# Re-pacing of the background adaptive-modulation steps inside the attention phase (V projection loop and first head pair)

A Trainium2 kernel in Tile, reviewed for correctness before it was run.

## The reference

~~~python
import jax, jax.numpy as jnp
from jax import lax
import numpy as np
D_MODEL = 1024
BATCH = 1
SEQ = 512
DEPTH = 2
CHUNK = 64
N_MIXERS = 2
N_SB_LAYERS = (DEPTH + 1) // 2
N_TM_LAYERS = DEPTH // 2
SB_HEADS = 16
SB_HEAD_DIM = D_MODEL // SB_HEADS
SB_QBLOCK = 128
TM_CHUNK = 128
TM_GROUPS = 8
TM_GROUP_DIM = D_MODEL // TM_GROUPS
D_FF = -(-8 * D_MODEL // (3 * 256)) * 256
EPS = 1e-6
kernel_name = "hybrid_stickbreak_tokenmlp_swiglu"
def rms_norm(x, g):
    xf = x.astype(jnp.float32)
    y = xf * lax.rsqrt(jnp.mean(xf * xf, axis=-1, keepdims=True) + EPS)
    return (y * g.astype(jnp.float32)).astype(x.dtype)
def layer_norm(x, g):
    xf = x.astype(jnp.float32)
    mu = jnp.mean(xf, axis=-1, keepdims=True)
    xc = xf - mu
    y = xc * lax.rsqrt(jnp.mean(xc * xc, axis=-1, keepdims=True) + EPS)
    return (y * g.astype(jnp.float32)).astype(x.dtype)
def ada_modulation(c, w, b):
    m = jax.nn.silu(c) @ w + b
    shift, scale, gate = jnp.split(m, 3, axis=-1)
    return shift[:, None, :], scale[:, None, :], gate[:, None, :]
def stick_breaking_attention(q, k, v):
    S = q.shape[2]
    scale = SB_HEAD_DIM ** -0.5
    outs = []
    for qb in range(S // SB_QBLOCK):
        q0 = qb * SB_QBLOCK
        kend = q0 + SB_QBLOCK
        z = jnp.einsum('bhtd,bhsd->bhts', q[:, :, q0:kend], k[:, :, :kend]).astype(jnp.float32) * scale
        t_idx = q0 + jnp.arange(SB_QBLOCK)[:, None]
        s_idx = jnp.arange(kend)[None, :]
        before = s_idx < t_idx
        log_beta = jax.nn.log_sigmoid(z)
        log_1m = jnp.where(before, jax.nn.log_sigmoid(-z), 0.0)
        later = lax.cumsum(log_1m, axis=3, reverse=True) - log_1m
        a = jnp.where(before, jnp.exp(log_beta + later), 0.0)
        outs.append(jnp.einsum('bhts,bhsd->bhtd', a.astype(v.dtype), v[:, :, :kend]))
    return jnp.concatenate(outs, axis=2)
def stick_breaking_mixer(h, w_qkv, w_o):
    B, S, D = h.shape
    qkv = (h @ w_qkv).reshape(B, S, 3, SB_HEADS, SB_HEAD_DIM)
    q = qkv[:, :, 0].transpose(0, 2, 1, 3)
    k = qkv[:, :, 1].transpose(0, 2, 1, 3)
    v = qkv[:, :, 2].transpose(0, 2, 1, 3)
    o = stick_breaking_attention(q, k, v)
    return o.transpose(0, 2, 1, 3).reshape(B, S, D) @ w_o
def token_mixing_mixer(h, w_in, ln_g, w_s, b_s, w_out):
    B, S, D = h.shape
    uv = jax.nn.gelu(h @ w_in)
    u, v = jnp.split(uv, 2, axis=-1)
    v = layer_norm(v, ln_g)
    n = S // TM_CHUNK
    v = v.reshape(B, n, TM_CHUNK, TM_GROUPS, TM_GROUP_DIM)
    pos = jnp.arange(TM_CHUNK)
    chunk_causal = (pos[:, None] // CHUNK) >= (pos[None, :] // CHUNK)
    ws = jnp.where(chunk_causal[None], w_s, 0.0).astype(v.dtype)
    sv = jnp.einsum('gts,bnsgc->bntgc', ws, v) + b_s.T[None, None, :, :, None]
    y = u * sv.reshape(B, S, D)
    return y @ w_out
def swiglu(h, w_gate, w_up, w_down):
    return (jax.nn.silu(h @ w_gate) * (h @ w_up)) @ w_down
def setup_inputs(seed: int = 0) -> dict:
    key = jax.random.key(seed)
    ks = jax.random.split(key, 24)
    D = D_MODEL
    def nrm(k, shape, s):
        return jax.random.normal(k, shape, jnp.float32) * s
    return {
        "x": nrm(ks[0], (BATCH, SEQ, D), 1.0),
        "c": nrm(ks[1], (BATCH, D), 1.0),
        "mix_ada_w": nrm(ks[2], (DEPTH, D, 3 * D), 0.5 * D ** -0.5),
        "mix_ada_b": nrm(ks[3], (DEPTH, 3 * D), 0.02),
        "mix_pre_g": 1.0 + nrm(ks[4], (DEPTH, D), 0.02),
        "mix_post_g": 1.0 + nrm(ks[5], (DEPTH, D), 0.02),
        "sb_w_qkv": nrm(ks[6], (N_SB_LAYERS, D, 3 * D), D ** -0.5),
        "sb_w_o": nrm(ks[7], (N_SB_LAYERS, D, D), D ** -0.5),
        "tm_w_in": nrm(ks[8], (N_TM_LAYERS, D, 2 * D), D ** -0.5),
        "tm_ln_g": 1.0 + nrm(ks[9], (N_TM_LAYERS, D), 0.02),
        "tm_w_s": nrm(ks[10], (N_TM_LAYERS, TM_GROUPS, TM_CHUNK, TM_CHUNK), TM_CHUNK ** -0.5),
        "tm_b_s": 1.0 + nrm(ks[11], (N_TM_LAYERS, TM_GROUPS, TM_CHUNK), 0.02),
        "tm_w_out": nrm(ks[12], (N_TM_LAYERS, D, D), D ** -0.5),
        "ffn_ada_w": nrm(ks[13], (DEPTH, D, 3 * D), 0.5 * D ** -0.5),
        "ffn_ada_b": nrm(ks[14], (DEPTH, 3 * D), 0.02),
        "ffn_pre_g": 1.0 + nrm(ks[15], (DEPTH, D), 0.02),
        "ffn_post_g": 1.0 + nrm(ks[16], (DEPTH, D), 0.02),
        "ffn_w_gate": nrm(ks[17], (DEPTH, D, D_FF), D ** -0.5),
        "ffn_w_up": nrm(ks[18], (DEPTH, D, D_FF), D ** -0.5),
        "ffn_w_down": nrm(ks[19], (DEPTH, D_FF, D), D_FF ** -0.5),
    }
def reference(x, c, mix_ada_w, mix_ada_b, mix_pre_g, mix_post_g, sb_w_qkv, sb_w_o,
              tm_w_in, tm_ln_g, tm_w_s, tm_b_s, tm_w_out, ffn_ada_w, ffn_ada_b,
              ffn_pre_g, ffn_post_g, ffn_w_gate, ffn_w_up, ffn_w_down):
    for i in range(DEPTH):
        shift, scale, gate = ada_modulation(c, mix_ada_w[i], mix_ada_b[i])
        h = rms_norm(x, mix_pre_g[i]) * (1.0 + scale) + shift
        j = i // N_MIXERS
        if i % N_MIXERS == 0:
            y = stick_breaking_mixer(h, sb_w_qkv[j], sb_w_o[j])
        else:
            y = token_mixing_mixer(h, tm_w_in[j], tm_ln_g[j], tm_w_s[j], tm_b_s[j], tm_w_out[j])
        x = x + gate * rms_norm(y, mix_post_g[i])
        shift, scale, gate = ada_modulation(c, ffn_ada_w[i], ffn_ada_b[i])
        h = rms_norm(x, ffn_pre_g[i]) * (1.0 + scale) + shift
        y = swiglu(h, ffn_w_gate[i], ffn_w_up[i], ffn_w_down[i])
        x = x + gate * rms_norm(y, ffn_post_g[i])
    return x
_drawn_inputs = setup_inputs
def setup_inputs(seed=0):
    import zlib
    import numpy as np
    out = dict(_drawn_inputs(seed))
    spreads = {}
    factors = {'mix_pre_g': 5.84,
     'mix_post_g': 6.536,
     'tm_ln_g': 59.49,
     'tm_b_s': 52.241,
     'ffn_pre_g': 5.039,
     'ffn_post_g': 22.288}
    for name, (base, spread) in spreads.items():
        noise = np.random.default_rng([zlib.crc32(name.encode()), seed]).standard_normal(out[name].shape)
        drawn = base * np.exp(spread * noise) if base else spread * noise
        out[name] = __import__('jax').numpy.asarray(drawn.astype(out[name].dtype))
    for name, factor in factors.items():
        out[name] = (out[name] * factor).astype(out[name].dtype)
    return out
~~~

## The kernel before

This version deadlocked:

~~~text
DeadlockException: Deadlock detected!
Tile wh_315_2065 (needed by I-2067, InstActivation from kernel.py::126) is waiting for a slot of tag 'wh' of pool 'wpool' (bufs=5); all of that tag's slots are held by wh_274_1744, wh_284_1832, wh_295_1934, wh_309_2053, wh_312_2059.
Tile raw_351_2385 (needed by I-2386, InstDMACopy from kernel.py::83) is waiting for a slot of tag 'raw' of pool 'wraw' (bufs=2); all of that tag's slots are held by raw_314_2063, raw_317_2069.
Tile rawy_451_2826 (needed by I-2828, InstDMACopy from kernel.py::83) is waiting for a slot of tag 'raw2' of pool 'wraw2' (bufs=2); all of that tag's slots are held by rawy_437_2797, rawy_439_2801.
Tile y_336_2224 (needed by I-2225, InstMatmult from kernel.py::70) is waiting for a slot of tag 'b' of pool 'psum' (bufs=6); all of that tag's slots are held by av_161_834, av_162_835, tw_159_832, tw_160_833, y_335_2220, z_132_640.
Tile acch_339_2263 (needed by I-2265, InstActivation from kernel.py::88) is waiting for a slot of tag 'acch' of pool 'adas' (bufs=1); all of that tag's slots are held by acch_329_2188.
If the tiles on a line above must be live at the same time, raise bufs= for their tag or give some of them another tag.
  line 1299, in kernel: with tile.TileContext(nc) as tc:
~~~

Parts that the change does not touch are left out, as marked.

~~~python
from contextlib import ExitStack
import numpy as np
import concourse.bass as bass
import concourse.tile as tile
from concourse import mybir
from concourse._compat import with_exitstack
F32 = mybir.dt.float32
F32R = mybir.dt.float32r
AF = mybir.ActivationFunctionType
ALU = mybir.AluOpType
P = 128
T = 512
NT = T // P
D = 1024
KD = D // P
DFF = 2816
KF = DFF // P
NPAIR = 8
EPS = 1e-6
NF = KF // 2
PAIRS = (tuple(range(NF)), (2, 4, 0, 6, 7, 1, 9, 10, 3, 5, 8))
SEVEN = ((2, 4, 6, 7, 9), (2, 4, 6, 7, 9, 10))
NLAST = 3
@with_exitstack
def trunk(ctx: ExitStack, tc: tile.TileContext, A: dict, out: bass.AP):
    nc = tc.nc
    consts = ctx.enter_context(tc.tile_pool(name="consts", bufs=1))
    wraw = ctx.enter_context(tc.tile_pool(name="wraw", bufs=2))
    wpool = ctx.enter_context(tc.tile_pool(name="wpool", bufs=5))
    adas = ctx.enter_context(tc.tile_pool(name="adas", bufs=1))
    npool = ctx.enter_context(tc.tile_pool(name="npool", bufs=2))
    small = ctx.enter_context(tc.tile_pool(name="small", bufs=4))
    s4 = ctx.enter_context(tc.tile_pool(name="s4", bufs=28))
    dram = ctx.enter_context(tc.tile_pool(name="dram", bufs=1, space=bass.MemoryType.DRAM))
    psum = ctx.enter_context(tc.tile_pool(name="psum", bufs=1, space=bass.MemoryType.PSUM))
# ... lines 36 to 41 left out
    def slot(dt, name, a=2, b=512):
        return s4.tile([P, a, b], dt, tag="s4", name=nm(name))
    def bank(name, tag="b"):
        return psum.tile([P, 512], F32, tag=tag, bufs=6 if tag == "b" else 2, name=nm(name))
# ... lines 46 to 62 left out
    def order(b, before):
        tc.add_manual_dep(
# ... lines 65 to 83 left out
    def split(hi, lo, src, hi_dve=False):
        if hi_dve:
            dve.tensor_copy(hi, src)
        else:
            act.activation(hi, src, AF.Copy)
        dve.tensor_tensor(lo, src, hi.bitcast(F32), ALU.subtract)
# ... lines 90 to 96 left out
    def wload():
# ... lines 98 to 101 left out
        raw = wraw.tile([P, a, b], F32, tag="raw", name=nm("raw"))
        load(raw[:], src)
        raws.append(raw)
    def wemit():
# ... lines 106 to 119 left out
        if key[0] == "wqk" and key[1]:
            act.activation(h[:], raw[:], AF.Copy)
            nc.vector.tensor_tensor(l[:], raw[:], h[:].bitcast(F32), ALU.subtract)
            if len(raws) == n + 1 and stream[n + 1][3][0] == "wqk":
                wload()
        else:
            act.activation(h[:], raw[:], AF.Copy)
            last_low[0] = nc.vector.tensor_tensor(l[:], raw[:], h[:].bitcast(F32), ALU.subtract)
        got.append((h, l))
    def wtile(a, b):
        turn[0] = (turn[0] + 1) % sum(c for _, c in wpools)
        pool = wpools[0][0] if turn[0] < wpools[0][1] else wpools[1][0]
        return (
            pool.tile([P, a, b], F32R, tag="wh", name=nm("wh")),
            pool.tile([P, a, b], F32R, tag="wl", name=nm("wl")),
        )
    def block_loads(idx):
        x = wraw.tile([P, KD, P], F32, tag="raw", name=nm("rawx"))
        y = fwork["raw"].tile([P, KD, P], F32, tag="raw2", name=nm("rawy"))
# ... lines 139 to 141 left out
    def blocks(xr, yr):
# ... lines 143 to 145 left out
        b21 = [fp.tile([P, 4, P], F32R, tag=f"b21{i}", name=nm("b21")) for i in range(2)]
        split(b21[0][:], b21[1][:], yr[:, 0:4, :])
        f13 = fp.tile([P, KD, P], F32, tag="f13", name=nm("f13"))
# ... lines 149 to 156 left out
        f24 = fp.tile([P, KD, P], F32, tag="f24", bufs=1, name=nm("f24"))
# ... lines 158 to 167 left out
    def down_blocks(raw):
        h, l = wtile(4, 256)
        split(h[:, 0:3, :], l[:, 0:3, :], raw[:, 0:3, :])
        f = fwork["pool"].tile([P, 4, 256], F32, tag="f24", bufs=1, name=nm("f"))
# ... lines 172 to 178 left out
        W = {n: (h[:, i, :], l[:, i, :]) for i, n in enumerate(("B11", "B21", "B22"))}
# ... lines 180 to 192 left out
    NH = 3
    NU = 5
# ... lines 195 to 228 left out
    st0 = tc.tile_pool(name="st0", bufs=1)
    stp = st0.__enter__()
    def ada0_raw(b, q):
        nk, n = (4, 256) if b < 2 else (2, 512)
        raw = stp.tile([P, nk, n], F32, tag="ra", bufs=8, name=nm("ada0"))
        load(raw[:], A["ada0s"][b, q] if b < 2 else A["ada0p"][b - 2, q])
        return raw
    cT = consts.tile([P, KD], F32, name="cT")
    load(cT[:], A["c"])
    x0, a0 = [], []
    for tt in range(NT):
# ... lines 240 to 242 left out
        if tt == 0:
            identt = consts.tile([P, P], F32, name="identt")
            load(identt[:], A["consts"][:, 0, :])
            cols = consts.tile([P, 4, KD], F32, name="cols")
            load(cols[:], A["cols"])
        elif tt == 3:
            a0.extend(ada0_raw(0, q) for q in range(2))
    wload()
# ... lines 251 to 253 left out
    ones_r = consts.tile([P, P], F32R, name="ones")[:]
    epsb = consts.tile([P, 1], F32, name="epsb")
    dve.memset(epsb[:], EPS)
    oneb = consts.tile([P, 2], F32, name="oneb")
# ... lines 258 to 260 left out
    sc = consts.tile([P, KD], F32, name="sc")
# ... lines 262 to 270 left out
    class Bg:
        def __init__(self, *parts, slots=0, lag=None, gap=2):
            self.slots = slots
            self.lag = slots if lag is None else lag
            self.gap = gap
            self.bank = lambda: bank("adaps", "p")
# ... lines 277 to 280 left out
        def run(self):
            for name, at, s, part in self.parts:
# ... lines 283 to 287 left out
                for k in range(KD + self.lag):
                    if k < KD:
                        if self.slots:
                            raw = slot(F32, "rawada", 1, D)[:, 0, :]
                        else:
                            raw = fwork["raw"].tile([P, D], F32, tag="raw2", name=nm("rawada"))[:]
# ... lines 294 to 298 left out
            for name, at, s, part in self.parts:
                acc = ada[name, at]
                if part:
                    row = A["pre_g"] if part == 1 else A["post_g"]
                    g = slot(F32, "g", 1, D)[:, 0, :]
                    load(g, row[s : s + 1, :].to_broadcast([P, D]))
                for b in range(2):
                    c = slice(b * 512, (b + 1) * 512)
                    h = adas.tile([P, 512], F32R, tag="acch", name=nm("acch"))
                    l = adas.tile([P, 512], F32R, tag="accl", name=nm("accl"))
# ... lines 309 to 314 left out
                    if part == 0:
                        act.activation(acc[:, c], ps[:], AF.Copy)
                    elif part == 1:
                        dve.scalar_tensor_tensor(acc[:, c], ps[:], 1.0, g[:, c], ALU.add, ALU.mult)
                    else:
                        dve.tensor_tensor(acc[:, c], ps[:], g[:, c], ALU.mult)
        def step(self, n=1):
            while n and next(self.gen, self) is not self:
                n -= 1
            return n
    def rms(part, first=None):
        bias = epsb
        if first is not None:
            bias = small.tile([P, 1], F32, tag="ss", name=nm("ss"))
            dve.tensor_scalar(bias[:], first, 1.0 / D, EPS, ALU.mult, ALU.add)
        sd = small.tile([P, 1], F32, tag="sd", name=nm("sd"))
        last_sqrt[0] = act.activation(sd[:], part, AF.Sqrt, bias=bias[:], scale=1.0 / D)
        r = small.tile([P, 1], F32, tag="r", name=nm("r"))
# ... lines 333 to 344 left out
    def boundary(s, tt, y, xin, hT, S, tag):
        halves = [slice(0, 512), slice(512, D)]
        sq = [small.tile([P, 1], F32, tag=f"sq{hf}", name=nm("sq")) for hf in range(2)]
        t = npool.tile([P, D], F32, tag="n", name=nm("t"))
# ... lines 349 to 356 left out
        xd[tt] = dram.tile([P, D], F32, tag=f"x{tt}", bufs=2, name=nm("xd"))
        nc.gpsimd.dma_start(out=xd[tt][:], in_=x)
        sx = small.tile([P, 1], F32, tag="sx", name=nm("sx"))
# ... lines 360 to 382 left out
    def sums(S, tt, a):
        if S is None or tt < 2:
            return
        c = slice((tt - 2) * P, (tt - 1) * P)
# ... lines 387 to 389 left out
        f, g = [npool.tile([P, 2, 4, P], F32, tag="n", name=nm("fs")) for _ in range(2)]
# ... lines 391 to 402 left out
    def x_load(tt):
        t = slot(F32, "x", 1, D)[:, 0, :]
        load(t, xd[tt][:] if tt in xd else A["x"][tt * P : (tt + 1) * P, :])
        return t
    def out_proj(s, nk, get_act, wkey, J, bg, hT, nxt=(), pre=None, S=None, steps=0, bg2=None):
        last = 0 if steps else 3
        mid = min(nk - J, -(-8 * len(bg.parts) // steps) + 1) if steps else None
        yp = None
        y = [[None, None] for _ in range(NT)]
        def step(k, tt, a, w, halves=(0, 1)):
            for hf in halves:
                if k == 0 or k == mid and tt == last:
                    y[tt][hf] = bank("y", "p" if tt == last else "b")
                mm3(
                    y[tt][hf][:],
                    a[0][:, tt * P : (tt + 1) * P], a[1][:, tt * P : (tt + 1) * P],
                    w[0][:, 0, hf * 512 : (hf + 1) * 512],
                    w[1][:, 0, hf * 512 : (hf + 1) * 512],
                    k == 0 or k == mid and tt == last, k == nk - 1 or k + 1 == mid and tt == last,
                )
        npre = 0
# ... lines 424 to 427 left out
        for k in range(nk - J):
            a = get_act(k)
            w = pre["w"][k] if k < npre else wget(wkey(k))
            for tt in range(NT):
                if k >= npre or tt not in pre["y"]:
                    step(k, tt, a, w)
            bg.step(steps)
            if bg2 is not None and mid is not None and k >= mid:
                bg2.step(1)
            if k + 1 == mid:
                yp = slot(F32, "yp")
                for hf in range(2):
                    act.activation(yp[:, hf, :], y[last][hf][:], AF.Copy)
                bg.step(99)
        bg.step(99)
        tail = [
            (k, get_act(k), wget(wkey(k), J + 1 if k == nk - J else 0))
            for k in range(nk - J, nk)
        ]
# ... lines 447 to 449 left out
        for tt in range(NT):
            for hf in range(2):
                for k, a, w in tail:
                    step(k, tt, a, w, (hf,))
            if tt == last and yp is not None:
                for hf in range(2):
                    dve.tensor_tensor(yp[:, hf, :], y[tt][hf][:], yp[:, hf, :], ALU.add)
                y[tt] = [yp[:, hf, :] for hf in range(2)]
            if tt < 2:
                boundary(s, tt, y[tt], xin, hT, S, "p" if last == 0 else "b")
                xs[tt + 2] = x_load(tt + 2)
        evacs, late = [], []
        for n, tt in enumerate((2, 3)):
            if nxt:
                evacs.append(nxt[n]())
            late.append(boundary(s, tt, y[tt], xin, hT, S, "p" if tt == 3 else "b"))
        if nxt:
            evacs.append(nxt[2]())
# ... lines 468 to 473 left out
    def sqrt_table():
        with tc.issue_after(last_act[0].ins):
            nc.scalar.preload_act_table_set("sqrt_and_others")
    bg0, bg = Bg("G0", slots=3, gap=1), Bg("A0", "B0", lag=1, gap=1)
    def ada_step(n=1):
        bg.step(bg0.step(n))
    add = consts.tile([P, KD, 2], F32, name="add")
    dve.tensor_copy(add[:, :, 1], cols[:, 1, :])
    dve.tensor_scalar(add[:, :, 0], cols[:, 0, :], 1.0, None, ALU.add)
    mul = consts.tile([P, KD, 2], F32, name="mul")
# ... lines 484 to 486 left out
    def norm0(tt):
        xt = x0[tt]
        junk = npool.tile([P, D], F32, tag="n", name=nm("junk"))
        sx = small.tile([P, 1], F32, tag="sx", name=nm("sx"))
# ... lines 491 to 494 left out
    def turn0(tt):
        xt = x0[tt]
        for q in range(2):
# ... lines 498 to 501 left out
            for k2 in range(2):
                dst = xhT[q * 2 + k2][:, :, tt * P : (tt + 1) * P]
                src = ps[:, k2 * 256 : (k2 + 1) * 256].rearrange("p (a b) -> p a b", a=2)
                if q and tt < 2:
                    dve.tensor_copy(dst, src)
                else:
                    act.activation(dst, src, AF.Copy)
    hT = new_hT()
    U = [[slot(F32R, "U", 4, 256) for _ in range(NT)] for _ in range(2)]
# ... lines 511 to 520 left out
    TURNS = (2, 3, 0, 1)
# ... lines 522 to 536 left out
    def ada0_sum(raws, n, nk, tag="acch"):
        acc = adas.tile([P, 512], F32, tag=tag, name=nm("acc"))
# ... lines 539 to 547 left out
    def sums0(ps, acc, k):
        for i in range(4):
            mm(ps[:, i : i + 1], acc[:, i * P : (i + 1) * P], onec, False, i == 3)
        ab = small.tile([P, 2, 2], F32, tag="ab", name=nm("ab"))
# ... lines 552 to 555 left out
    def row0(raws):
# ... lines 557 to 560 left out
        row = stp.tile([P, 256], F32, tag="row", bufs=2, name=nm("row"))
# ... lines 562 to 566 left out
    def scales(ps, k):
        ab = small.tile([P, 2, 2], F32, tag="ab", name=nm("ab"))
# ... lines 569 to 602 left out
    for b in range(1, 4):
# ... lines 604 to 606 left out
        qk0_step(2 * b - 2)
        an = [ada0_raw(b + 2, q) for q in range(4)] if b < 3 else []
        if b == 1:
            v_step(vb, 0, 1, wv0[0])
# ... lines 611 to 619 left out
        if b == 2:
            bg0.step(3)
        qk0_step(2 * b - 1)
        if b == 3:
            bg0.step(1)
    for k in (6, 7):
        v_step(vb, 0, k, wv0[3])
        bg0.step(1)
        qk0_step(k)
        bg0.step(1)
    cc = stp.tile([P, P], F32, name="cc")
    load(cc[:], A["consts"][:, 2, :])
    act.activation(ones_r, cc[:], AF.Copy)
    st0.__exit__(None, None, None)
    fwork["raw"] = ctx.enter_context(tc.tile_pool(name="wraw2", bufs=2))
# ... lines 635 to 638 left out
    with tc.tile_pool(name="att", bufs=1) as att, tc.tile_pool(name="att2", bufs=2) as att2:
# ... lines 640 to 644 left out
                q[:, 1, :], pq[:], 0.125, q[:, 0, :].bitcast(F32), ALU.mult, ALU.subtract
            )
            qk[i] = [q]
        def evac_k(i, pk):
            kt = slot(F32R, "k")
            split(kt[:, 0, :], kt[:, 1, :], pk[:])
            qk[i].append(kt)
        early = {"y": {3: [None, None], 2: [None, None]}, "w": []}
        def filler():
            for i in range(1, NPAIR):
                for e, evac in enumerate((evac_q, evac_k)):
                    pb = bank("pqk", "p")
                    w = wget(("wqk", i, e))
                    for k in range(KD):
                        h, l = hTk(hT, k, 0, T)
                        mm3(pb[:], w[0][:, k, :], w[1][:, k, :], h, l, k == 0, k == KD - 1)
                        if k == KD - 1:
                            evac(i, pb)
                        yield
            early["w"].extend(wget(("wo", k)) for k in range(NEARLY))
            for tt, y in early["y"].items():
                tok = slice(tt * P, (tt + 1) * P)
                for k, w in enumerate(early["w"]):
                    for hf in range(2):
                        if k == 0:
                            y[hf] = bank("y", "p" if tt == 3 else "b")
                        c = slice(hf * 512, (hf + 1) * 512)
                        mm3(
                            y[hf][:], o8[k][:, 0, tok], o8[k][:, 1, tok],
                            w[0][:, 0, c], w[1][:, 0, c], k == 0, False,
                        )
                        yield
        NEARLY = 4
        FIRST = (8, 9)
        FILLS = (2, 3, 2, 2, 2, 2, 3)
        LAST = (2, 2, 2, 2, 2, 1, 1), (1, 2, 1, 1, 1, 1, 1), (2, 0, 2, 0, 2, 2, 0)
        fgen = filler()
        def fill(n, at=None):
            for j in range(n):
                next(fgen, None)
                if at is not None and j in [min(a, n - 1) for a in at]:
                    ada_step()
        B31, B2, B0 = (3, 1), (2,), (0,)
        gaps = {}
        for js in (B31, B2, B0):
            at, n = {}, 0
            for h in range(2):
                for j in js:
                    at[h, j] = n
                    n += T - P * j + 1
            t = att.tile([P, -(-n // 16) * 16], F32, name=nm("ones"))[:, : n - 1]
            nc.gpsimd.memset(t, 0.0)
            for o in at.values():
                if o:
                    nc.gpsimd.memset(t[:, o - 1 : o], 1.0)
                load(t[:, o : o + P], A["consts"][:, 1, :])
            gaps[js] = t, at, n - 1
        g = att.tile([P, 1040], F32, name="ga")
        nc.gpsimd.memset(g[:], 0.0)
        left = {True: [att.tile([P, 1040], F32, name=nm("left")) for _ in range(3)],
                False: [att.tile([P, 528], F32, name=nm("left"))]}
        def attend(i):
            weights, fs = {}, []
            vhf = i // 4
            def layout(js):
                offs, N = {}, 0
                for j in js:
                    offs[j] = N
                    N += T - P * j
                return offs, N
            def scores(js):
                q, kt = qk[i]
                offs, N = layout(js)
                for j in js:
                    o, n = offs[j], T - P * j
                    js_ = slice(j * P, (j + 1) * P)
                    for t, (a, b) in enumerate(((0, 0), (0, 1), (1, 0))):
                        for h in range(2):
                            hr = slice(64 * h, 64 * h + 64)
                            mm(
                                zb[h][:, o : o + n], q[hr, a, js_], kt[hr, b, j * P : T],
                                j == js[0] and t == 0, t == 2,
                            )
                tri, at, M = gaps[js]
                free = left[js[0] != 2]
                r = free.pop(0)
                free.append(r)
                with tc.issue_after(table.ins):
                    for h in range(2):
                        for j in js:
                            o, n = at[h, j], T - P * j
                            last_act[0] = act.activation(
                                g[:, o : o + n], zb[h][:, offs[j] : offs[j] + n], AF.Sigmoid, scale=-1.0
                            )
                dve.tensor_tensor_scan(r[:, :M], g[:, :M], tri, 1.0, ALU.mult, ALU.max)
                for h in range(2):
                    for j in js:
                        weights[h, j] = r, at[h, j]
            turned = {}
            def flip(blocks, h):
                ps = tw[h]
                n = 0
                for jj, js in blocks:
                    for j in js:
                        r, o = weights[h, j]
                        o += (jj - j) * P
                        transpose(ps[:, n : n + P], r[:, o : o + P])
                        n += P
                ar = att2.tile([P, 2, T], F32R, tag="ar", name=nm("ar"))
                act.activation(ar[:, 0, :n], ps[:, :n], AF.Identity, bias=minus)
                dve.scalar_tensor_tensor(
                    ar[:, 1, :n], ps[:, :n], 1.0, ar[:, 0, :n].bitcast(F32),
                    ALU.subtract, ALU.subtract,
                )
                turned[blocks[0][0], h] = ar
            def values(blocks, h, stop):
                ar = turned[blocks[0][0], h]
                start = blocks is LATE
                n = 0
                for jj, js in blocks:
                    w = len(js) * P
                    for e in range(2):
                        mm(
                            av[h][:, js[0] * P : js[0] * P + w],
                            U[vhf][jj][:, i % 4, h * P : (h + 1) * P], ar[:, e, n : n + w],
                            start and n + e == 0, stop and jj == 3 and e == 1,
                        )
                    n += w
            def gather():
                f = slot(F32, "of", 1, 512)[:, 0, :]
                fs.append(f)
                for h in range(2):
                    main, cross = [slice(64 * e, 64 * e + 64) for e in (h, 1 - h)]
                    act.activation(f[main, :], av[h][cross, :], AF.Copy)
                for h in range(2):
                    main = slice(64 * h, 64 * h + 64)
                    dve.tensor_tensor(f[main, :], av[h][main, :], f[main, :], ALU.add)
            def part():
                o = slot(F32R, "o")
                o8.append(o)
                split(o[:, 0, :], o[:, 1, :], fs[0])
            return scores, flip, values, gather, part
        with tc.issue_after(last_sqrt[0].ins):
            table = nc.scalar.preload_act_table_set("sigmoid_and_others")
        pe["chain"] = True
        evac_q(0, pq0)
        evac_k(0, pk0)
        LATE = ((2, (2,)), (3, (2, 3)))
        EARLY = ((0, (0,)), (1, (0, 1))), ((2, (0, 1)), (3, (0, 1)))
        vb = [bank("v1") for _ in range(NT)]
        zb = [bank("z") for _ in range(2)]
        bg.bank = lambda: zb[0]
        cur = attend(0)
        for k in range(KD):
            if k % 2 == 0:
                wv = wget(("wv", 1, k // 2))
            v_step(vb, 1, k, wv)
            if k in (3, 5):
                cur[0](B31 if k == 3 else B2)
            if k in (1, 2, 6):
                ada_step()
            if k > 3:
                tt = TURNS[k - 4]
                u_step(vf0, 0, tt, vs0[tt])
        vf1 = v_evac(vb, lambda: npool.tile([P, 2, 512], F32, tag="n", name=nm("vf")))
        def shifted1(n):
            vs = att.tile([P, 512], F32, tag="vs", name=nm("vs"))
            return shifted(vf1, TURNS[n], vs[:])
        vs1 = shifted1(0)
        dve.chain = True
        tw = [bank("tw") for _ in range(2)]
        av = [bank("av") for _ in range(2)]
        turn_av = iter(av)
        bg0.bank = lambda: next(turn_av)
        fill(3, (1,))
        cur[0](B0)
        for n in FIRST:
            fill(n, (2, 6))
        for i in range(NPAIR):
            scores, flip, values, gather, part = cur
            more = i + 1 < NPAIR
            F = iter(FILLS if i < 5 else LAST[i - 5])
            flip(LATE, 0)
            flip(LATE, 1)
            if i:
                last_part()
            fill(next(F))
            if more:
                cur = attend(i + 1)
                cur[0](B31)
            fill(next(F), (1,))
            values(LATE, 0, False)
            values(LATE, 1, False)
            fill(next(F))
            flip(EARLY[0], 0)
            flip(EARLY[0], 1)
            if i < 4:
                u_step(vf1, 1, TURNS[i], vs1)
                vs1 = shifted1(i + 1) if i < 3 else None
            fill(next(F))
            if more:
                cur[0](B2)
            fill(next(F), (1,))
            values(EARLY[0], 0, False)
            values(EARLY[0], 1, False)
            flip(EARLY[1], 0)
            flip(EARLY[1], 1)
            fill(next(F))
            if more:
                cur[0](B0)
            fill(next(F), (1,) if i > 3 else ())
            values(EARLY[1], 0, True)
            values(EARLY[1], 1, True)
            gather()
            last_part = part
        last_part()
        for _ in fgen:
            pass
        ada_step(99)
        pe["chain"] = dve.chain = False
    wpool2 = ctx.enter_context(tc.tile_pool(name="wpool2", bufs=1))
    wpools.append((wpool2, 1))
    def act_split(src):
        t = slot(F32R, "as")
        split(t[:, 0, :], t[:, 1, :], src)
        return t[:, 0, :], t[:, 1, :]
    jpool = ctx.enter_context(tc.tile_pool(name="jpool", bufs=1))
    junk = jpool.tile([P, D], F32, name="junk")
    fpool = ctx.enter_context(tc.tile_pool(name="fpool", bufs=2))
    fwork["pool"] = fpool
    class Ffn:
        def __init__(self, s, li, hT, S):
            self.s, self.li, self.hT, self.S = s, li, hT, S
            self.act = []
            self.ws = {}
        def w(self, f, look):
            if f not in self.ws:
                self.ws[f] = [wget(("wgu", self.li, f, e), look) for e in range(2)]
            return self.ws[f]
        def unit(self, f, lo, n, look=3):
            w = self.w(f, look)
            g = bank("gu")
            gp, up = g[:, :n], g[:, n:]
            for pb, ww in ((gp, w[0]), (up, w[1])):
                for k in range(KD):
                    h, l = hB(self.hT, k, lo, n)
                    mm3(pb, ww[0][:, k, :], ww[1][:, k, :], h, l, k == 0, k == KD - 1)
            def evac():
                if f // 2 == len(self.act):
                    self.act.append(slot(F32, "act"))
                st = fpool.tile([P, 768], F32, tag="e", name=nm("silu"))
                last_act[0] = act.activation(st[:, :n], gp, AF.Silu)
                dve.tensor_tensor(
                    self.act[f // 2][:, f % 2, lo : lo + n], st[:, :n], up, ALU.mult
                )
            return evac
        def first(self):
            return [lambda f=f: self.unit(f, 0, 256, 2) for f in range(NH)]
        def seven(self, f):
            W = wget(("blocks", (self.li, f - NH)), 1)
            R1, R2, R3 = [bank(n)[:, :256] for n in ("r1", "r2", "r3")]
            S = {n: (lambda k, t=self.S[n]: (t[0][:, k, :], t[1][:, k, :])) for n in "1234"}
            S["A11"] = lambda k: hB(self.hT, k, 0, 256)
            S["A12"] = lambda k: hB(self.hT, k + 4, 0, 256)
            S["A22"] = lambda k: hB(self.hT, k + 4, 256, 256)
            def product(o, a, b, start, stop):
                for k in range(4):
                    h, l = S[a](k)
                    wh, wl = W[b](k)
                    mm3(o, wh, wl, h, l, start and k == 0, stop and k == 3)
            e = fpool.tile([P, 3, 256], F32, tag="e", name=nm("e"))
            gu = npool.tile([P, 2, T], F32, tag="n", name=nm("gu"))
            lo, hi = slice(0, 256), slice(256, T)
            s1, u1, s5 = [e[:, i, :] for i in range(3)]
            product(R1, "A11", "B11", True, False)
            act.activation(s1, R1, AF.Copy)
            product(R2, "A12", "B21", True, True)
            dve.tensor_tensor(gu[:, 0, lo], R2, s1, ALU.add)
            product(R3, "1", "T1", True, False)
            act.activation(s5, R3, AF.Copy)
            product(R1, "2", "T2", False, False)
            act.activation(u1, R1, AF.Copy)
            product(R3, "4", "B22", False, True)
            dve.tensor_tensor(gu[:, 1, lo], R3, u1, ALU.subtract)
            product(R1, "3", "T3", False, False)
            dve.tensor_tensor(gu[:, 1, hi], s5, R1, ALU.subtract)
            def rest():
                product(R1, "A22", "T4", False, True)
                act.activation(gu[:, 0, lo], gu[:, 0, lo], AF.Silu)
                last_act[0] = act.activation(gu[:, 0, hi], R1, AF.Silu)
                if f // 2 == len(self.act):
                    self.act.append(slot(F32, "act"))
                dve.tensor_tensor(
                    self.act[f // 2][:, f % 2, :], gu[:, 0, :], gu[:, 1, :], ALU.mult
                )
            return rest
        def units(self, bg0):
            for f in range(NH):
                self.unit(f, 256, 256)()
            for f in range(NH, KF):
                self.seven(f)()
                if f % 3:
                    bg0.step(1)
            bg0.step(99)
        def run(self, bg0, bg, bg2, steps, nhT, nxt, nS=None):
            self.units(bg0)
            out_proj(
                self.s, KF, lambda k: act_split(self.act[k // 2][:, k % 2, :]),
                lambda k: ("wdown", k), 4, bg, nhT, nxt, None, nS, steps, bg2,
            )
        def last(self, bg0):
            self.units(bg0)
            G = ada["G", 3].rearrange("p (h q c) -> p h q c", h=2, q=2)
            kept = {}
            def operands(q, p):
                a = self.act[p]
                t = slot(F32R, "ah"), slot(F32R, "al")
                split(t[0][:], t[1][:], a[:])
                def A(e, c):
                    return lambda s: [
                        u[:, c, s * 256 + e * P : s * 256 + e * P + P] for u in t
                    ]
                ops = {f"A{e + 1}{c + 1}": A(e, c) for e in range(2) for c in range(2)}
                if p not in SEVEN[q]:
                    return ops
                if p not in kept:
                    f = slot(F32, "S", 4, 256)
                    kept[p] = f
                    v = a[:].rearrange("p c (s e t) -> p c s e t", s=2, e=2)
                    S1, S2, S3, S4 = [
                        f[:, i, :].rearrange("p (s t) -> p s t", s=2) for i in range(4)
                    ]
                    dve.tensor_tensor(S1, v[:, 0, :, 1, :], v[:, 1, :, 1, :], ALU.add)
                    dve.tensor_tensor(S2, S1, v[:, 0, :, 0, :], ALU.subtract)
                    dve.tensor_tensor(S3, v[:, 0, :, 1, :], v[:, 0, :, 0, :], ALU.subtract)
                    dve.tensor_tensor(S4, v[:, 1, :, 0, :], S2, ALU.subtract)
                f = kept[p]
                g = slot(F32R, "Sh", 4, 256), slot(F32R, "Sl", 4, 256)
                split(g[0][:], g[1][:], f[:])
                def S(i):
                    return lambda s: [u[:, i, s * P : (s + 1) * P] for u in g]
                ops.update({f"S{i + 1}": S(i) for i in range(4)})
                return ops
            def eight(p, O, W, banks, s, es, start):
                w = [[t[:, 2 * c : 2 * c + 2, :] for t in W] for c in range(2)]
                for e in es:
                    for c in range(2):
                        h, l = O[f"A{e + 1}{c + 1}"](s)
                        o = banks["XY"[e], s][:].rearrange("p (h c) -> p h c", h=2)
                        mm3(o, h, l, w[c][0], w[c][1], start and c == 0, False)
            SUMS = (
                ("Z", 0, "A11", "B11"), ("W", 0, "S1", "T1"), ("Z", 1, "S2", "T2"),
                ("W", 1, "S3", "T3"), ("X", 0, "A12", "B21"), ("X", 1, "S4", "B22"),
                ("Y", 0, "A22", "T4"),
            )
            def seven(O, W, banks, fresh):
                for n, i, a, b in SUMS:
                    for s in range(2):
                        h, l = O[a](s)
                        mm3(
                            banks[n, s][:, i * 256 : (i + 1) * 256], h, l, *W[b],
                            (n, s) in fresh, False,
                        )
                        fresh.discard((n, s))
            def common(banks):
                us = []
                for s in range(2):
                    u = fpool.tile([P, 4, 256], F32, tag="f13", name=nm("u"))
                    z = [banks["Z", s][:, i * 256 : (i + 1) * 256] for i in range(2)]
                    w = [banks["W", s][:, i * 256 : (i + 1) * 256] for i in range(2)]
                    act.activation(u[:, 0, :], z[0], AF.Copy)
# ... lines 1016 to 1021 left out
            def whole(us, banks, tt, q):
# ... lines 1023 to 1026 left out
                sq = small.tile([P, 1], F32, tag=f"sq{q}{tt}", bufs=1, name=nm("sq"))
# ... lines 1028 to 1034 left out
            O = operands(0, PAIRS[0][0])
            for q in range(2):
                banks = {(n, s): bank(n, "p" if n == "W" else "b") for n in "ZWXY" for s in range(2)}
                fresh = set(banks)
                tail = []
                us = None
                for n, p in enumerate(PAIRS[q]):
                    W = wget(("wdn", q, p), 2)
                    now = O
                    if n + 1 < NF or q == 0:
                        O = operands(*((q, PAIRS[q][n + 1]) if n + 1 < NF else (1, PAIRS[1][0])))
                    if p in SEVEN[q]:
                        seven(now, W, banks, fresh)
                        if p == [i for i in PAIRS[q] if i in SEVEN[q]][-1]:
                            us = common(banks)
                    elif q == 1 and n >= NF - NLAST:
                        tail.append((p, now, W))
                    else:
                        for s in range(2):
                            eight(p, now, W, banks, s, (0, 1), ("X", s) in fresh)
# ... lines 1055 to 1096 left out
    STEPS = 2
# ... lines 1098 to 1103 left out
    def gmlp(bg, hT, nhT, nS, nxt):
        wsr = wraw.tile([P, KD, P], F32, tag="raw", name="wsr")
# ... lines 1106 to 1124 left out
        for k in range(KD):
            if k % 2 == 0:
                wv = wget(("win_v", 0, k // 2))
            for tt in range(NT):
                v_mm(vb, tt, k, wv)
            bg.step(STEPS)
        for tt in range(NT):
            v_gelu(vb, tt, 0)
        vb = [bank("v") for _ in range(NT)]
        for k in range(4):
            if k % 2 == 0:
                wv = wget(("win_v", 1, k // 2))
            for tt in range(NT):
                v_mm(vb, tt, k, wv)
            bg.step(STEPS)
        bg.step(99)
        tail = [wget(("win_v", 1, j)) for j in (2, 3)]
        st = small.tile([P, NT, 2, 6], F32, tag="bns", bufs=1, name=nm("bns"))
        mv = small.tile([P, NT, 2], F32, tag="mv", bufs=1, name=nm("mv"))
# ... lines 1144 to 1150 left out
        sd = small.tile([P, 28], F32, tag="sd4", bufs=1, name=nm("sd4"))[:, :NT]
        act.activation(sd, mv[:, :, 1], AF.Sqrt, bias=epsb[:])
        r = small.tile([P, NT], F32, tag="r4", bufs=1, name=nm("r4"))
# ... lines 1154 to 1161 left out
        def mix(m):
# ... lines 1163 to 1170 left out
            t = fpool.tile([P, 768], F32, tag="e", name=nm("svt"))[:, :T]
# ... lines 1172 to 1181 left out
        def part(k):
            w = wget(("wout", k), 2)
            pre["w"].append(w)
            for tt, y in pre["y"].items():
                for hf in range(2):
                    if k == 0:
                        y[hf] = bank("y", "p" if tt == 3 else "b")
                    c = slice(hf * 512, (hf + 1) * 512)
                    tok = slice(tt * P, (tt + 1) * P)
# ... lines 1191 to 1199 left out
        out_proj(
            2, KD, lambda k: sp[k], lambda k: ("wout", k), 4, bg, nhT, nxt, pre, nS,
        )
    hT1, hT2, hT3 = {}, {}, {}
    S1, S3 = {}, {}
    f0, f1 = Ffn(1, 0, hT1, S1), Ffn(3, 1, hT3, S3)
    out_proj(
        0, KD, lambda k: (o8[k][:, 0, :], o8[k][:, 1, :]), lambda k: ("wo", k),
        4, bg, hT1, f0.first(), early, S1,
    )
    bg2 = Bg("A2", "B2", lag=1, gap=3)
# ... lines 1211 to 1288 left out
def kernel(**inputs):
# ... lines 1290 to 1294 left out
    for k, v in _layout(i).items():
        arrays["in_" + k] = v
        aps[k] = nc.dram_tensor("in_" + k, v.shape, mybir.dt.from_np(v.dtype), kind="ExternalInput").ap()
    out = nc.dram_tensor("out_0", (T, D), F32, kind="ExternalOutput").ap()
# ... lines 1299 to 1303 left out
~~~

## The change

The background generators `bg0` (gate G0) and `bg` (scale A0 and shift B0) interleave their weight loads, accumulations and partition sums with attention. `bg` borrows score bank `zb[0]` for its sums, so it has to end before the early output projection takes the score banks over. The change advances `bg` three times in the V loop, beside the unchanged `bg0` steps, and once more in head pair 0. All of A0 and B0 is then summed before the last head pair starts.

~~~diff
--- before.py
+++ after.py
@@ -801,9 +801,11 @@
             v_step(vb, 1, k, wv)
             if k in (3, 5):
                 cur[0](B31 if k == 3 else B2)
             if k in (1, 2, 6):
-                ada_step()
+                bg0.step(1)
+            elif k in (0, 4, 7):
+                bg.step(1)
             if k > 3:
                 tt = TURNS[k - 4]
                 u_step(vf0, 0, tt, vs0[tt])
         vf1 = v_evac(vb, lambda: npool.tile([P, 2, 512], F32, tag="n", name=nm("vf")))
@@ -851,9 +853,9 @@
             flip(EARLY[1], 1)
             fill(next(F))
             if more:
                 cur[0](B0)
-            fill(next(F), (1,) if i > 3 else ())
+            fill(next(F), (1,) if i > 3 or i == 0 else ())
             values(EARLY[1], 0, True)
             values(EARLY[1], 1, True)
             gather()
             last_part = part
~~~

## The check

The check is the build for the chip, then a run in the instruction-level simulator with its race detector on. The run must end, and the outputs must be finite and agree with the reference within bounds. The ways it can end:

A. it passes
B. a data race: two accesses to the same memory (SBUF, PSUM or DRAM) that nothing orders, a PSUM bank conflict among them
C. a semaphore race: a wait that different increments can meet, or an increment or clear that is not ordered with a wait and can change what the wait sees
D. deadlock or hang: instructions wait on each other for ever, whether the build finds the cycle, the simulator stops, or the run times out
E. NaN or inf turns up in an output or on the way
F. wrong values: finite, but they differ from the reference by more than the check allows
G. a read of memory that was never written or still holds another tile's data, or an access out of bounds
H. the build refuses the kernel: no space, an operand or instruction that the hardware rules do not allow, or a check of the builder such as low-precision accumulation
I. the chip stops the program with an error

## The review, before the run

**Cause of the earlier deadlock.** `pe["chain"]` appears to keep the matmuls in code order. The six `b` banks are two `z`, two `tw` and two `av`. `y_335` and `y_336` are the early `y[2]` banks and need both `z` slots. `z_132` is `zb[0]`, still owed to later `bg` sums because of `bg.bank = lambda: zb[0]`. The question is whether `bg` now ends before `y[2]` is first written.

**Filler position.** The filler yields 7·2·8 = 112 times for q/k and 16 times for early y. The fills use 3+8+9 = 20, then 5·16 = 80, then 12, 8 and 8, which totals 128. Yields 113–120 (`y[3]`, tag `p`) fall in pair 6. Yields 121 and 122, which take the two `b` banks, are the first fill of pair 7.

**Length of `bg`.** Two parts of `KD + lag` = 9 give 18 yields. Four halves with `gap=1` give 4 more, and the 23rd call ends it. Part of the body is not shown, but the tile names in the report test this count. Between `y_321` and the `ar` pair 327/328 lie two `ar` names and three others. The three fit `g`, `acch` and `accl` at step 19. `acch_329` is then step 20 at the end of pair 6, and `acch_339` is step 21 in pair 7, right after `ar` 337/338. So the old version stood at 20 of 23 when pair 7 began.

**New count.**
- V loop, k = 0, 4, 7: 3 steps.
- The five `ada_step` calls before pair 0: two finish `bg0`'s yields, the third ends it and passes its step on. `bg` reaches 6.
- Pair 0: 3 steps, to 9. Pairs 1–3: 2 each, to 15. Pair 4: to 18. Pair 5: to 21.
- Pair 6: 22 at the second fill and 23 at the fifth, where `bg` ends. The third call does nothing.

The last `zb` use is then `cur[0](B0)` for pair 7, issued in pair 6. Both `z` slots come free before yield 121.

**`bg0`.** It has 8 visible steps earlier and 3 in the loop at the same k, so 11 = 8+3 loads and accumulations. Its two sums still fall after `bg0.bank = lambda: next(turn_av)`, and exactly two `next` calls are made. This is unchanged.

**`zb[0]` sharing.** Sums run at steps 20–23, between score groups. Each is written after the preceding sigmoid reads and evacuated before the next scores. Tile orders both. Scores restart with `j == js[0] and t == 0`, and that start clears the whole bank's written bits, so a sum cannot leak into scores.

**`raw2`.** `fwork["raw"]` is set before the V loop, so a step at k = 0 is legal. Lag 1 with two buffers keeps two tiles live. The memory formerly in `st0` is ordered by tile releases.

**`acch`/`accl`, one buffer.** `bg0` finishes with them before pair 0, and `bg` first uses them at step 19 in pair 5. Each matmul that reads them precedes the next split in code order.

**`s4`, 28 slots.** `g` now lives in pair 5 instead of pairs 6–7. Assuming `hT` takes 8 slots, the rest is `U[1]` 4, q/k 4, `o` 5, `of` 1, `g` 1 and the accumulators G0, A0 and B0 3, about 26. `U[0]` is dead by then.

**`wh`.** The reported holders fit `wo` 0–4. `wh_315` waits for `wo` 0, which the early y and then `out_proj` release; `y_336` does not need `wh_315`. That line was a consequence of the deadlock. Two ACT instructions were waiting on slots at once, so ACT is not held to code order.

**Numerics.** Order and operands within each sum are the same. Only the time of issue moves. After attention, `ada_step(99)` and `bg.step(99)` on an exhausted generator do nothing.

**Least trust.** The handover from `early` into `out_proj`, with five `wh` slots and six `b` banks. The previous build never scheduled past it, and part of that code is not shown.

A 0.83, B 0.03, C 0.01, D 0.07, E 0.01, F 0.03, G 0.01, H 0.01, I 0.00

Forecast: A.

## The result

The version passed the check. It also gave the right result on a Trainium2 chip.

## Why

**Placing the old deadlock in code order.** The report gives `acch_329`, `y_335`, `y_336` and `acch_339`. Counting names forward along the code from the last fill of pair 6:
- `acch` 329 and `accl` 330 come from one `bg` step.
- `of` 331 comes from `gather()`.
- Two `ar` from `flip(LATE, ...)` take 332 and 333, and `o` from `last_part()` takes 334.
- `y_335` and `y_336` come from the first fill of pair 7.
- Two `ar` from `flip(EARLY[0], ...)` take 337 and 338.
- `acch_339` comes from the next `bg` step, in the fifth fill. The second fill of pair 7 has length 0 and makes no step.

The count lands exactly on the printed numbers.

**Who waited for whom.** `y_336` (I-2225) needed the last `b` slot, held by `z_132`. Of the two score banks, only `zb[0]` has uses later in the code, through `bg.bank = lambda: zb[0]`. `acch_339` (I-2265) was waiting for `acch_329`, so some use of `acch_329`, most likely the matmul that reads it, had not been scheduled. That fits a matmul issued one step after its split, with `gap=1`. That step lies after `y_336`, and `pe["chain"] = True` fits matmuls kept in code order. So `y_336` waited for `z_132`, and `z_132` waited for sums that stood behind `y_336`.

**Why the new pacing clears it.** By the loop lengths and `gap=1` (the yields themselves are left out of the listing), `bg` ends on its 23rd call: 2·9 for loads, 4 gaps, and one call to finish. The old version stood at 20 when pair 7 began. The change adds three calls in the V loop (`elif k in (0, 4, 7)`) and one in pair 0 (`or i == 0`). The 23rd call now falls in the fifth fill of pair 6. The `y[2]` banks are first written at filler yields 121 and 122, in the first fill of pair 7. After the 23rd call `zb[0]` has one use left, pair 7's `cur[0](B0)`, which is also in pair 6.

**How thin the margin is.** Pair 6 has one spare call, in its last fill. By this count, one step fewer still ends in time. Two fewer would push the last sum into pair 7, behind `y_336`, and by the same count bring the same cycle back (not run). The three loop steps alone would reach 23 on the last call of pair 6, while the pair 0 step alone would not be enough. Neither was run alone.

**`bg0`.** It still gets `bg0.step(1)` at k = 1, 2 and 6, so it does not run early into `bg0.bank = lambda: next(turn_av)`. Putting `bg0.step(2)` there could have started its sums before that bank was set (not run).

**`zb[0]` shared with the scores.** Each `bg` step in a pair follows a group of scores and the sigmoids that read the bank. Tile orders the sum's write after those reads, and the next scores after the evacuation. Scores reopen the bank with `j == js[0] and t == 0`, so no sum leaks in.

**Early loads.** `bg` at k = 0 takes `fwork["raw"]`, which is assigned before the loop. Had the assignment come later, the build could have failed on a missing key (not run).

**The other waits in the report.** `wh_315` and `raw_351` waited on tags whose `bufs` did not change, and the new build passes. Those waits were therefore consequences.

**Not settled.** Parts of the body of `Bg.run`, its yields among them, are left out, so 23 is inferred. The pass shows only that four extra steps are enough.

## On a chip

On the shared bank `zb[0]`, the Trainium skill's page "PSUM — Partial Sum Buffer" says the hardware does not arbitrate when two engines touch one bank and quadrant at once, but raises an error and may return wrong data. The chip run reported above gave the right result, so nothing of that kind showed in that run.

## The review in hindsight

The review was right. The deciding step was its new count, "22 at the second fill and 23 at the fifth, where `bg` ends", set against yields 121 and 122 in the first fill of pair 7. It also placed the `wh` line correctly as a consequence.

One step is left unexplained. It says "the tile names in the report test this count" and then rests on `y_321` and on `ar` pairs 327/328 and 337/338. None of these names is in the report; they come from counting along the code between printed names, which the review does not say. The printed names 329, 335, 336 and 339 place two `bg` steps in the code but do not number them; the numbers 20 and 21 rest on the names counted before 329.

It also did not say why `acch_339` waited for `acch_329`, which is the trace of a sum's matmul trailing its split by one step. Nor did it state that the margin is a single step.

## What to carry to other kernels

When background work borrows a PSUM bank, its last matmul into that bank must stand in code order before the first matmul into the tile that needs that bank's slot, if the matmuls are kept in code order. After a change of pacing, count the generator's calls to its end against the trip where the slot is wanted, and note that a fill of length 0 makes no call. In a deadlock report, separate the cycle from waits that merely pile up behind it; here the `wh` and `raw` lines went away with no change to their `bufs`.
